# A change to a kernel

A Trainium2 kernel in Tile. Each change is traced through the code before it is run; then its result is given, and at the end why.

## The inputs

From the reference program:

~~~python
D_MODEL = 1024
BATCH = 1
SEQ = 256
DEPTH = 2
CTX_LEN = 256
GRID_W = 64
DA_HEADS = 6
DA_DIM = 32
DA_VDIM = 2 * DA_DIM
MLA_HEADS = 6
MLA_NOPE = 64
MLA_ROPE = 32
MLA_VDIM = 64
MLA_Q_RANK = 256
MLA_KV_RANK = 128
RET_HEADS = 4
RET_DIM = 64
RET_CHUNK = 128
DA_WIDTH = DA_HEADS * DA_VDIM
MLA_WIDTH = MLA_HEADS * MLA_VDIM
RET_WIDTH = RET_HEADS * RET_DIM
MIX_WIDTH = DA_WIDTH + MLA_WIDTH + RET_WIDTH
IN_SPLIT_SIZES = (DA_HEADS * 2 * DA_DIM, DA_HEADS * 2 * DA_DIM, DA_HEADS * DA_VDIM,
                  MLA_Q_RANK, MLA_KV_RANK, MLA_ROPE,
                  RET_WIDTH, RET_WIDTH, RET_WIDTH, RET_WIDTH)
IN_COLS = sum(IN_SPLIT_SIZES)
ATTN_ROT_DIM = 32
ROPE_BASE = 10000.0
Q_BLOCK = 128
N_EXPERTS = 16
N_GROUPS = 4
EXPERTS_PER_GROUP = N_EXPERTS // N_GROUPS
TOPK_GROUP = 1
TOP_K = 2
D_EXPERT = 512
ROUTED_SCALE = 1.0
N_MOD = 6
ALPHA = (2 * DEPTH) ** 0.25
BETA = (8 * DEPTH) ** -0.25
LN_EPS = 1e-5
RMS_EPS = 1e-6
~~~

The reference program's inputs, by name, type and shape:

~~~text
x: float32 [1, 256, 1024]
c: float32 [1, 1024]
ctx: float32 [1, 256, 1024]
c_ctx: float32 [1024]
w_ada: float32 [2, 1024, 6144]
b_ada: float32 [2, 6144]
w_in: float32 [2, 1024, 2592]
da_lambda: float32 [2, 4, 32]
da_subln: float32 [2, 64]
mla_q_norm: float32 [2, 256]
mla_w_uq: float32 [2, 256, 576]
mla_kv_norm: float32 [2, 128]
mla_w_ukv: float32 [2, 128, 768]
ret_decay_f: float32 [2, 4]
ret_decay_b: float32 [2, 4]
w_out: float32 [2, 1024, 1024]
ln1_g: float32 [2, 1024]
ln1_b: float32 [2, 1024]
router_w: float32 [1024, 16]
router_b: float32 [16]
exp_w1: float32 [2, 16, 1024, 512]
exp_w3: float32 [2, 16, 1024, 512]
exp_w2: float32 [2, 16, 512, 1024]
ln2_g: float32 [2, 1024]
ln2_b: float32 [2, 1024]
~~~

## The kernel

This version passes the check below. Parts that the changes do not touch are left out, as marked.

~~~python
import math
from contextlib import ExitStack
import numpy as np
import concourse.bass as bass
import concourse.tile as tile
from concourse import mybir
F32 = mybir.dt.float32
F32R = mybir.dt.float32r
BF = mybir.dt.bfloat16
I32 = mybir.dt.int32
AF = mybir.ActivationFunctionType
ALU = mybir.AluOpType
AX = mybir.AxisListType
# ... lines 14 to 17 left out
LN_EPS = 1e-5
# ... lines 19 to 89 left out
    slots = np.array([s for plan in PLANS for s in sum(plan, [])])
# ... lines 91 to 100 left out
        self.tiles = {}
# ... lines 102 to 104 left out
    def add_ring(self, pool, bufs, tag, limit, halves=False, most=None):
# ... lines 106 to 159 left out
def build(tc, x_in, ctx_in, wada, win, wout, wexp, wqkv, rw, prm_in, bro_in, lnr, cst_in, out, dbg=None):
# ... lines 161 to 163 left out
    V, A = Engine(nc.vector, load, "V"), Engine(nc.scalar, load, "A")
    G, T, S = nc.gpsimd, nc.tensor, nc.sync
# ... lines 166 to 179 left out
        for _, w in CHUNKS:
# ... lines 181 to 232 left out
    cp = es.enter_context(tc.tile_pool(name="cp", bufs=1))
    ring = es.enter_context(tc.tile_pool(name="ring", bufs=1))
    hlp = es.enter_context(tc.tile_pool(name="hlp", bufs=4))
# ... lines 236 to 254 left out
    ident = C("ident")
    eps_l = cp.tile([128, 1], F32, name="eps_l")
    V.memset(eps_l, LN_EPS)
    one = cp.tile([128, 1], F32, name="one")
    V.memset(one, 1.0)
    mean_of = cp.tile([128, 1], F32, name="mean_of")
    V.memset(mean_of, 1.0 / 1024)
    tab = cp.tile([128, 1], F32, name="tab")
# ... lines 263 to 265 left out
    def copy(out, in_, eng=None):
        if eng is None:
            n = int(np.prod(out.shape[1:]))
            eng = "A" if load["A"] + n / 1.2 + 170 < load["V"] + n / 0.96 + 70 else "V"
        if eng == "A":
            A.copy(out, in_)
        else:
            V.tensor_copy(out, in_)
    def level():
        load["A"] = load["V"] = 0.0
    def acc():
        return ps.tile([128, 512], F32, tag="acc", name="acc", bufs=2)
    def tpb():
        return ps.tile([128, 512], F32, tag="tp", name="tp", bufs=2)
    def sbig():
        return ps.tile([128, 1024], F32, tag="s", name="s", bufs=2)
# ... lines 282 to 288 left out
        T.matmul(o, lhsT=lh, rhs=rh, start=start, stop=False, skip_group_check=True)
        T.matmul(o, lhsT=lh, rhs=rl, start=False, stop=False, skip_group_check=True)
        T.matmul(o, lhsT=ll, rhs=rh, start=False, stop=stop, skip_group_check=True)
# ... lines 292 to 312 left out
        A.activation(t1, t1, AF.Exp, scale=-1.0)
        V.tensor_scalar_add(t2, t1, 1.0)
        A.activation(t3, t2, AF.Ln)
        V.tensor_scalar(ueq, t2, 1.0, None, op0=ALU.is_equal)
# ... lines 317 to 332 left out
    modT = [cp.tile([128, 6, 8, 2], F32, name=f"modT{l}") for l in range(2)]
# ... lines 334 to 374 left out
        tp = tpb()
# ... lines 376 to 395 left out
    def spread(dst, src, q0, scale=1.0):
# ... lines 397 to 411 left out
    class Norm:
        def __init__(self, pool, n, bufs=2):
            self.st = pool.tile([128, n, 2, 6], F32, tag="bst", name="bst", bufs=bufs)
            self.mv = pool.tile([128, n, 2], F32, tag="bmv", name="bmv", bufs=bufs)
# ... lines 416 to 419 left out
        def finish(self, shift):
            mv, rs = self.mv, self.rs
# ... lines 422 to 446 left out
            h = p.tile([128, 8, w], F32R, tag="A", name=nm + "H")
# ... lines 448 to 478 left out
    def attention(l, mx, at, hH, hL, mix):
# ... lines 480 to 482 left out
        tiles = range(NT)
# ... lines 484 to 556 left out
        kT = mx.tile([96, 6, 512], F32, tag="A", name="kT")
# ... lines 558 to 632 left out
        sums = at.tile([128, NT, 16], F32, name="sums")
# ... lines 634 to 636 left out
        def mean_square(b):
            sq = at.tile([128, 512], F32, tag="w5", name="sq", bufs=3)
# ... lines 639 to 684 left out
                KK = [hlp.tile([128, 2, 512], F32R, tag="wh", name="KK") for _ in range(2)]
# ... lines 686 to 710 left out
        def da(b, s):
# ... lines 712 to 714 left out
            for hd in range(2):
                row_ = 2 * b + hd
# ... lines 717 to 755 left out
        dx = hlp.tile([128, 2, 512], F32, tag="wh", name="dx")
# ... lines 757 to 766 left out
        for d_, (lp, lgx, tab, pc) in enumerate(((lpf, lgf, "cp1", "rp"), (lpb, lgb, "cm", "p"))):
            for p_ in range(2):
                A.activation(XI[:, d_, p_], C(tab), AF.Exp, scale=lp[:, p_:p_ + 1])
            A.activation(zeta[:, d_], lgx, AF.Exp, scale=C(pc))
            A.activation(cd[:, d_], lp, AF.Exp, scale=128.0)
# ... lines 772 to 774 left out
        for dst, src, c0 in ((rkT, zkv, 0), (rqT, zqg, 0), (gT, zqg, 256)):
            for p_ in range(2):
                tp = tpb()
                for i in tiles:
                    T.transpose(tp[:, 128 * i:128 * i + 128], src[:, i, c0 + 128 * p_:c0 + 128 * p_ + 128], ident)
                copy(dst[:, p_, :], tp[:, :W])
# ... lines 781 to 783 left out
        for d_ in range(2):
            for p_ in range(2):
                G.tensor_tensor(qx[d_][:, p_].rearrange("p (i t) -> p i t", t=128),
                                rqT[:, p_].rearrange("p (i t) -> p i t", t=128),
                                XI[:, d_, p_].unsqueeze(1).to_broadcast([128, NT, 128]), op=ALU.mult)
        U = at.tile([128, 6, 2, 128], F32, name="U", tag="U")
        jobs = [(0, 2), (0, 3), (1, 3), (1, 2), (0, 0), (1, 1)]
        for n, (d_, i) in enumerate(jobs):
            kz = at.tile([128, 4, 64], F32, tag="tok", name="kz", bufs=3)
            G.tensor_tensor(kz, zkv[:, i, 0:256].rearrange("p (h d) -> p h d", d=64),
                            zeta[:, d_, :].unsqueeze(2).to_broadcast([128, 4, 64]), op=ALU.mult)
            o = acc()
# ... lines 796 to 798 left out
            V.scalar_tensor_tensor(U[:, n], o[:, :256].rearrange("p (a b) -> p a b", a=2), 64.0,
                                   C("blk").unsqueeze(1).to_broadcast([128, 2, 128]), op0=ALU.mult, op1=ALU.mult)
# ... lines 801 to 803 left out
        for p_ in range(2):
            cf, cb_ = cd[:, 0, p_:p_ + 1], cd[:, 1, p_:p_ + 1]
            V.scalar_tensor_tensor(ST[:, 0, p_], U[:, 0, p_], cf, U[:, 1, p_], op0=ALU.mult, op1=ALU.add)
            V.scalar_tensor_tensor(ST[:, 1, p_], U[:, 2, p_], cb_, U[:, 3, p_], op0=ALU.mult, op1=ALU.add)
            V.scalar_tensor_tensor(ST[:, 2, p_], ST[:, 0, p_], cf, U[:, 4, p_], op0=ALU.mult, op1=ALU.add)
            V.scalar_tensor_tensor(ST[:, 3, p_], ST[:, 1, p_], cb_, U[:, 5, p_], op0=ALU.mult, op1=ALU.add)
# ... lines 810 to 812 left out
        for i in tiles:
# ... lines 814 to 816 left out
            o = sbig()
# ... lines 818 to 825 left out
        for p_ in range(2):
            o = acc()
            for i in tiles:
                oc = o[:, 128 * i:128 * i + 128]
                first = True
                for d_, st in ((0, sf), (1, sb_)):
                    if i in st:
                        T.matmul(oc, lhsT=st[i][:, p_], rhs=qx[d_][:, p_, 128 * i:128 * i + 128],
                                 start=first, stop=False, skip_group_check=True)
                        first = False
                for e in range(2):
                    T.matmul(oc[64 * e:64 * e + 64], lhsT=zkv[:, i, 256 + 128 * p_ + 64 * e:320 + 128 * p_ + 64 * e],
                             rhs=AR[i][:, 2 * e + p_], start=False, stop=True, skip_group_check=True)
            copy(mix[:, 6 + p_, :], o[:, :W])
            mean_square(6 + p_)
            G.tensor_tensor(mix[:, 6 + p_, :], mix[:, 6 + p_, :], gT[:, p_, :], op=ALU.mult)
            fill(1)
        sc_mla = 96 ** -0.5
        def mla(hp, s):
            nk = 512 if s == 0 else 256
            ATs = []
            for e in range(2):
                h = 2 * hp + e
                o = sbig()
# ... lines 850 to 860 left out
                for qt in range(2):
                    A.activation(P[:, qt, :nk], v[:, qt], AF.Exp, bias=mxv[:, qt:qt + 1], scale=sc_mla,
                                 accum_out=sums[:, 2 * s + qt, 10 + h:11 + h])
# ... lines 864 to 869 left out
        for hp in range(3):
# ... lines 871 to 876 left out
            else:
                V.reciprocal(Rr[:, :, 8 + 2 * hp:10 + 2 * hp], sums[:, :, 8 + 2 * hp:10 + 2 * hp])
# ... lines 879 to 884 left out
        V.reciprocal(Rr[:, :, 14:16], sums[:, :, 14:16])
# ... lines 886 to 888 left out
    def second_norm(l):
        xT, x2 = x1t["T"][:, 0], x1t["t"]
        for k in range(8):
            V.tensor_scalar(xT[:, k], xT[:, k], gains("ln2g", l)[:, k:k + 1], gains("ln2b", l)[:, k:k + 1], op0=ALU.mult,
                            op1=ALU.add)
        for i in range(2):
            for n in range(2):
                tp = tpb()
                for k in range(4):
                    T.transpose(tp[:, 128 * k:128 * k + 128], xT[:, 4 * n + k, 128 * i:128 * i + 128], ident)
                copy(x2[:, i, 512 * n:512 * n + 512], tp)
    mixer = Mix(0)
    at_stack = ExitStack()
    at = at_stack.enter_context(tc.tile_pool(name="at0", bufs=1, side="right"))
# ... lines 903 to 915 left out
    for l in range(DEPTH):
# ... lines 917 to 919 left out
        tiles = range(NT)
        ns = 1 if last else 2
        if l:
            at_stack = ExitStack()
            at = at_stack.enter_context(tc.tile_pool(name=f"at{l}", bufs=1, side="right"))
# ... lines 925 to 937 left out
        for b in by_time:
            copy(mH[:, b, :], mix[:, b, :])
# ... lines 940 to 946 left out
        lnp = lns.enter_context(tc.tile_pool(name=f"lnp{l}", bufs=1))
# ... lines 948 to 964 left out
        tp = tpb()
        for s in range(ns):
            for a in range(2):
                G.tensor_tensor(rws[:, s, :, 16 * a:16 * a + 16], rwt, rt_of[l][:, 1 + a, s].unsqueeze(2).to_broadcast([128, 8, 16]),
                                op=ALU.mult)
            for k in range(8):
                T.matmul(tp[:, 32 * s:32 * s + 32], lhsT=one.to_broadcast([128, 128]), rhs=rws[:, s, k],
                         start=(k == 0), stop=(k == 7), skip_group_check=True)
        V.tensor_copy(csum.rearrange("p s c -> p (s c)"), tp[:, :32 * ns])
        lgt = acc()
        lgs = lnp.tile([128, NT, 16], F32, name="lgs")
        rbs = ExitStack()
        for i in tiles:
            st = i // 2
            m2r, gpr, bpr = rowt[3 * st:3 * st + 3]
# ... lines 980 to 982 left out
            xT = lnp.tile([128, 8, 128], F32, tag="xT", name="xT", bufs=2)
            halves = [slice(512 * n, 512 * n + 512) for n in range(2)]
            os_ = []
            for n in range(2):
                o = acc() if n else sbig()[:, 0:512]
# ... lines 988 to 1007 left out
            for n, c in enumerate(halves):
                tn = lnp.tile([128, 512], F32, tag="tn", name="tn", bufs=3)
                V.tensor_mul(tn, os_[n], m2r[:, c])
                V.scalar_tensor_tensor(xn[:, c], xn[:, c], ALPHA, tn, op0=ALU.mult, op1=ALU.add)
                tp = tpb()
                for k in range(4):
                    T.transpose(tp[:, 128 * k:128 * k + 128], xn[:, 512 * n + 128 * k:512 * n + 128 * k + 128], ident)
                A.copy(xT[:, 4 * n:4 * n + 4, :], tp.rearrange("p (k t) -> p k t", t=128))
                for k in range(4 * n, 4 * n + 4):
                    T.matmul(lgt[:, 16 * i:16 * i + 16], lhsT=xT[:, k, :], rhs=rws[:, st, k, 0:16], start=(k == 0),
                             stop=(k == 7), skip_group_check=True)
                nrm.half(0, n, xn[:, c])
            mean, rs, shift = nrm.finish(True)[0]
            lg_ = lgs[:, i]
            V.scalar_tensor_tensor(lg_, csum[:, st, 0:16], mean, lgt[:, 16 * i:16 * i + 16], op0=ALU.mult, op1=ALU.subtract)
            V.tensor_scalar(lg_, lg_, rs, -1.0, op0=ALU.mult, op1=ALU.mult)
            V.tensor_tensor(lg_, lg_, csum[:, st, 16:32], op=ALU.add)
            if i == NT - 1:
                A.activation(tab, rs, AF.Sigmoid)
            A.activation(xn, xn, AF.Identity, bias=shift, scale=rs)
            for c, eng in zip(halves, (V, G)):
                eng.tensor_tensor(h2[:, c], xn[:, c], gpr[:, c], op=ALU.mult)
                eng.tensor_tensor(h2[:, c], h2[:, c], bpr[:, c], op=ALU.add)
# ... lines 1031 to 1035 left out
        def small(name, shape, dt=F32):
            return rp_.tile([128] + shape, dt, name=name)
        scr = small("scr", [NT, 16])
        A.activation(scr, lgs, AF.Sigmoid)
        if not last:
            xT = x1t["T"]
            ab = lnp.tile([128, 2, 8], F32, name="ab")
            for a, g in enumerate(("ln1g", "ln1b")):
                V.tensor_scalar_mul(ab[:, a], gains(g, l), ALPHA)
            for k in range(8):
                tp = tpb() if k % 2 else sbig()[:, 0:512]
                for i in tiles:
                    T.transpose(tp[:, 128 * i:128 * i + 128], x1[:, i, 128 * k:128 * k + 128], ident)
                A.activation(xT[:, :, k], tp.rearrange("p (s t) -> p s t", s=2), AF.Identity, bias=ab[:, 1, k:k + 1],
                             scale=ab[:, 0, k:k + 1])
# ... lines 1051 to 1054 left out
        V.tensor_tensor(cho, scr, B("rb")[:, None, :].to_broadcast([128, NT, 16]), op=ALU.add)
# ... lines 1056 to 1066 left out
        V.tensor_tensor(g2, g2, g3, op=ALU.max)
# ... lines 1068 to 1070 left out
        def first_max(v, desc, n, outm):
            V.reduce_max(r1, v, axis=AX.X)
            V.tensor_tensor(outm, v, r1.unsqueeze(2).to_broadcast([128, NT, n]), op=ALU.is_equal)
            V.tensor_tensor(outm, outm, desc[:, None, :].to_broadcast([128, NT, n]), op=ALU.mult)
            V.reduce_max(r1, outm, axis=AX.X)
            V.tensor_tensor(outm, outm, r1.unsqueeze(2).to_broadcast([128, NT, n]), op=ALU.is_equal)
# ... lines 1077 to 1080 left out
        gb = gm.rearrange("p i g -> p (i g)").unsqueeze(2).to_broadcast([128, NT * 4, 4])
        V.tensor_tensor(cmv, cho.rearrange("p i (g e) -> p (i g) e", e=4), gb, op=ALU.mult)
        gneg = small("gneg", [NT * 4])
        V.tensor_scalar(gneg, gm.rearrange("p i g -> p (i g)"), 1e30, -1e30, op0=ALU.mult, op1=ALU.add)
        V.tensor_tensor(cmv, cmv, gneg.unsqueeze(2).to_broadcast([128, NT * 4, 4]), op=ALU.add)
# ... lines 1086 to 1088 left out
        V.scalar_tensor_tensor(cm, o1, -2e30, cm, op0=ALU.mult, op1=ALU.add)
# ... lines 1090 to 1094 left out
        pp = acc()
        for i in tiles:
            T.matmul(pp[:, 16 * i:16 * i + 16], lhsT=tri_b, rhs=seb[:, i, :], start=True, stop=(i == 0),
                     skip_group_check=True)
            for j in range(i):
                T.matmul(pp[:, 16 * i:16 * i + 16], lhsT=ones_b, rhs=seb[:, j, :], start=False, stop=(j == i - 1),
                         skip_group_check=True)
        for j in tiles:
            T.matmul(pp[:, 16 * NT:16 * NT + 16], lhsT=ones_b, rhs=seb[:, j, :], start=(j == 0), stop=(j == NT - 1))
        per_expert = small("pos1", [NT, 16])
        V.scalar_tensor_tensor(per_expert, pp[:, :16 * NT].rearrange("p (i e) -> p i e", e=16), 1.0, se, op0=ALU.add,
# ... lines 1106 to 1108 left out
        def on_tiles(pos, p):
            n = pos.shape[2]
            def bc(name):
                return CL(name)[:, None, 0:n].to_broadcast([128, NT, n])
# ... lines 1113 to 1115 left out
            V.scalar_tensor_tensor(pos, p, -1.0, t, op0=ALU.add, op1=ALU.add)
# ... lines 1117 to 1119 left out
        V.scalar_tensor_tensor(key, pp[:, 16 * NT:16 * NT + 16], 16.0, C("keya"), op0=ALU.mult, op1=ALU.add)
# ... lines 1121 to 1124 left out
        V.tensor_tensor(s256, key.unsqueeze(1).to_broadcast(bc3), key.unsqueeze(2).to_broadcast(bc3), op=ALU.is_gt)
        V.reduce_sum(rank, s256, axis=AX.X)
        V.tensor_tensor(slot_of, rank.unsqueeze(1).to_broadcast(bc3), CL("srank").unsqueeze(2).to_broadcast(bc3),
                        op=ALU.is_equal)
        def by_slot(dst, src):
            V.tensor_tensor(s256, slot_of, src.unsqueeze(1).to_broadcast(bc3), op=ALU.mult)
            V.reduce_sum(dst, s256, axis=AX.X)
# ... lines 1132 to 1135 left out
        _, regs = nc.values_load_multi_w_load_instructions(
            eidi[0:1, 0:16], engines=[mybir.EngineType.SP], min_val=0, max_val=NE - 1,
            skip_runtime_bounds_check_because="the numbers of the sixteen experts")
        slot_expert.update({(l, s): r for s, r in enumerate(regs)})
# ... lines 1140 to 1144 left out
        for i in tiles:
# ... lines 1146 to 1148 left out
        ex = exs.enter_context(tc.tile_pool(name=f"ex{l}", bufs=1))
# ... lines 1150 to 1152 left out
        def gates_of():
            V.tensor_mul(gt, scr, se)
            den = small("den", [NT])
            V.reduce_sum(den, gt, axis=AX.X)
            V.reciprocal(den, den)
            V.tensor_tensor(gt, gt, den.unsqueeze(2).to_broadcast([128, NT, 16]), op=ALU.mult)
        def tiles_beyond():
            nxf = small("nxf", [1])
            V.reduce_sum(nxf, VX.rearrange("p m e -> p (m e)"), axis=AX.X)
            nxi = small("nxi", [1], I32)
            V.tensor_copy(nxi, nxf)
            return nc.values_load(nxi[0:1, 0:1], min_val=0, max_val=16 * NM,
                                  skip_runtime_bounds_check_because="at most so many tiles for each expert")
        def next_beyond():
# ... lines 1167 to 1170 left out
            V.reduce_max(xr, wxf, axis=AX.X)
# ... lines 1172 to 1174 left out
            V.reduce_sum(eo, wx.rearrange("p m e -> p e m"), axis=AX.X)
            xs_ = small("xs", [16])
            xb = small("xb", [1])
            V.reduce_sum(xs_[:, :NM], wx, axis=AX.X)
            V.tensor_mul(xs_[:, :NM], xs_[:, :NM], C("iota")[:, 1:NM + 1])
            V.reduce_sum(xb, xs_[:, :NM], axis=AX.X)
# ... lines 1181 to 1184 left out
            V.reduce_sum(ef, xs_, axis=AX.X)
# ... lines 1186 to 1188 left out
            V.tensor_tensor(t16, posm, eo[:, None, :].to_broadcast([128, NT, 16]), op=ALU.mult)
            V.reduce_sum(pj, t16, axis=AX.X)
            V.tensor_scalar(pj, pj, xb, None, op0=ALU.subtract)
            V.tensor_tensor(t16, gts[:, :, :, 0], eo[:, None, :].to_broadcast([128, NT, 16]), op=ALU.mult)
            gj = small("gj", [NT, 2])
            V.reduce_sum(gj[:, :, 0], t16, axis=AX.X)
# ... lines 1195 to 1200 left out
        def beyond_products(xo, ei, yy, halves_of_tile):
            e_reg = nc.values_load(ei[0:1, 0:1], engines=[mybir.EngineType.SP], min_val=0, max_val=NE - 1,
                                   skip_runtime_bounds_check_because="the number of one of the sixteen experts")
            hh = sbig()
            uo = ex.tile([128, 512], F32, tag="u", name="uo", bufs=2)
            for c in range(6):
# ... lines 1207 to 1214 left out
                if c == 3:
# ... lines 1216 to 1218 left out
                    tp = tpb()
                    for k in range(4):
                        T.transpose(tp[:, 128 * k:128 * k + 128], uo[:, 128 * k:128 * k + 128], ident)
                    V.tensor_copy(xo[0], tp.rearrange("p (k t) -> p k t", t=128))
                if c >= 4:
                    for k in range(2):
                        kk = 2 * (c - 4) + k
                        for n in range(2):
                            T.matmul(yy[:, 512 * n:512 * n + 512], lhsT=xo[0][:, kk, :],
                                     rhs=wt[k][:, 512 * n:512 * n + 512], start=(kk == 0),
                                     stop=(kk == 3), skip_group_check=True)
        halves = [slice(512 * n, 512 * n + 512) for n in range(2)]
        plan = PLANS[l]
        NX = len(plan)
# ... lines 1233 to 1238 left out
        def ones_at(t):
            Os[t] = []
            for i in tiles:
                O = rp_.tile([128, 128], F32, tag="O", name="O", bufs=2 * NT)
                for n, s in enumerate(slots_of(l, t)):
# ... lines 1244 to 1246 left out
                    else:
                        V.scalar_tensor_tensor(O, C("iota"), pos, O, op0=ALU.is_equal, op1=ALU.add)
                Os[t].append(O)
        def sums_at(o, O, of):
            for i in tiles:
                T.matmul(o, lhsT=O[i], rhs=of(i), start=(i == 0), stop=(i == NT - 1), skip_group_check=True)
        def gates_at(t, O, o):
# ... lines 1254 to 1256 left out
            def take(dst):
                for n, (_, p0, np_) in enumerate(plan[t]):
                    V.tensor_copy(dst[p0:p0 + np_], o[p0:p0 + np_, 2 * n:2 * n + 1])
            return take
        def transposed_ones(dst, O):
            tp = tpb()
            for i in tiles:
                T.transpose(tp[:, 128 * i:128 * i + 128], O[i], ident)
            copy(dst, tp[:, 0:W])
        def mm6(ops, start, stop, order):
            same = ops[0][0] is ops[1][0]
            for j, ps_ in enumerate(order):
                for n, (o, lh, ll, rh, rl) in enumerate(ops):
                    T.matmul(o, lhsT=ll if ps_ == 2 else lh, rhs=rl if ps_ == 1 else rh,
                             start=start and j == 0 and not (same and n), stop=stop and j == 2 and not (same and not n),
                             skip_group_check=True)
        PF = 512
        def wsplit(raw):
            h = hlp.tile([128, 1024], F32R, tag="wh", name="wh")
            lo = hlp.tile([128, 1024], F32R, tag="wl", name="wl")
            A.copy(h, raw)
            c = 1024 - PF
            V.tensor_tensor(lo[:, :c], raw[:, :c], h[:, :c].bitcast(F32), op=ALU.subtract)
            G.tensor_tensor(lo[:, c:], raw[:, c:], h[:, c:].bitcast(F32), op=ALU.subtract)
            return h, lo
        def up(t, between):
            o = sbig()
            x = xs_of.pop(t)
            for c in range(4):
# ... lines 1286 to 1295 left out
                else:
                    for c2 in range(2):
                        raw = ws.take()
                        for q in range(2):
                            kk = 4 * (c % 2) + 2 * c2 + q
                            for r0, r1, e in groups(t):
                                T.matmul(o[r0:r1, halves[c // 2]], lhsT=x[:, kk, r0:r1], rhs=raw[e][:, halves[q]],
                                         start=(kk == 0), stop=(kk == 7), skip_group_check=True)
# ... lines 1304 to 1306 left out
            u = ex.tile([128, 512], F32, tag="u", name="u", bufs=2)
# ... lines 1308 to 1311 left out
        def hidden(t):
            u = us[t]
            tp = tpb()
            for k in range(4):
                T.transpose(tp[:, 128 * k:128 * k + 128], u[:, 128 * k:128 * k + 128], ident)
            uH = ex.tile([128, 4, 128], F32R, tag="uH", name="uH", bufs=2)
            d = uH.rearrange("p k t -> p (k t)")
            if len(plan[t]) == 1:
                uL = ex.tile([128, 4, 128], F32R, tag="uL", name="uL", bufs=2)
                A.copy(d, tp)
                V.tensor_sub(uL.rearrange("p k t -> p (k t)"), tp, d.bitcast(F32))
                us[t] = uH, uL
            else:
                copy(d.bitcast(F32), tp)
                us[t] = uH[:].bitcast(F32)
        def down(t, between=((),) * 4, final=None):
            o = sbig()
            u = us.pop(t)
            if len(plan[t]) == 1:
                uH, uL = u
                for kk in range(4):
# ... lines 1333 to 1335 left out
                    mm6([(o[:, halves[n]], uH[:, kk, :], uL[:, kk, :], h[:, halves[n]], lo[:, halves[n]])
# ... lines 1337 to 1341 left out
            else:
                for kk in range(4):
                    raw = ws.take()
                    for n in range(2):
                        for r0, r1, e in groups(t):
                            T.matmul(o[r0:r1, halves[n]], lhsT=u[:, kk, r0:r1], rhs=raw[e][:, halves[n]],
                                     start=(kk == 0), stop=(kk == 3), skip_group_check=True)
# ... lines 1349 to 1352 left out
            for n in range(2):
                yH = ex.tile([128, 512], F32R, tag="yH", name="yH", bufs=2)
                yL = ex.tile([128, 512], F32R, tag="yL", name="yL", bufs=2)
                src = o[:, halves[n]]
                if final is not None:
                    ym = ex.tile([128, 512], F32, tag="u", name="ym", bufs=2)
                    V.tensor_mul(ym, src, final[:, halves[n]])
                    src = ym
                A.copy(yH, src)
# ... lines 1362 to 1370 left out
        for i in tiles:
            for x in (first_two, gts):
                G.tensor_scalar(x[:, i, :, 1], C("p").to_broadcast([128, x.shape[2]]), 1.0, 128.0 * i + 1.0, op0=ALU.mult,
                                op1=ALU.add)
        V.tensor_copy(first_two[:, :, :, 0], gt[:, :, 0:2])
        def at_slots():
            by_slot(cnt, pp[:, 16 * NT:16 * NT + 16])
            for i in tiles:
# ... lines 1379 to 1382 left out
            V.tensor_tensor(end, end, cnt, op=ALU.add)
            for m in range(NM):
                V.tensor_scalar(VX[:, m, :], end, 128.0 * (m + 1), None, op0=ALU.is_gt)
        if last:
            at_slots()
            f = x1t["f"]
            G.memset(f, 0.0)
            gains1 = ex.tile([16, 128], F32, name="gains1")
            for n in range(2):
                nc.scalar.dma_start(gains1[8 * n:8 * n + 8], lnr[n, l].rearrange("(k c) -> k c", c=128))
            def first_gain(which, op):
                lr = ex.tile([128, 1024], F32, name="lr")
                spread(lr, gains1, 8 * which, ALPHA)
                for i in tiles:
                    G.tensor_tensor(x1[:, i, :], x1[:, i, :], lr, op=op)
            def pick(dst, O):
                for k2 in range(2):
                    tp = tpb()
                    for kk in range(4):
                        k = 4 * k2 + kk
                        for i in tiles:
                            T.matmul(tp[:, 128 * kk:128 * kk + 128], lhsT=h2a[:, i, 128 * k:128 * k + 128], rhs=O[i],
                                     start=(i == 0), stop=(i == NT - 1), skip_group_check=True)
                    copy(dst[:, 4 * k2:4 * k2 + 4, :].rearrange("p k t -> p (k t)"), tp)
            def dispatch(j):
                xs_of[j] = ex.tile([128, 8, 128], F32, tag="x", name="x", bufs=2)
                pick(xs_of[j], Os[j])
            def to_tokens(j):
# ... lines 1411 to 1414 left out
                gates_at(j, O, acc())(gms[j])
            def combine(j, n, dst):
                yH, yL = ys_of[j][n]
                for i in tiles:
                    oc = acc()
                    OT = OTs[j][:, 128 * i:128 * i + 128]
                    T.matmul(oc, lhsT=OT, rhs=yH, start=True, stop=False, skip_group_check=True)
                    T.matmul(oc, lhsT=OT, rhs=yL, start=False, stop=True, skip_group_check=True)
                    d = dst(i)[:, halves[n]]
                    V.tensor_add(d, d, oc)
            def combines(j):
                return [lambda n=n: combine(j, n, lambda i: f[:, i]) for n in range(2)]
# ... lines 1427 to 1435 left out
            m5r = ex.tile([128, 1024], F32, name="m5r")
            spread(m5r, rows_of[l], 48)
            with tc.manual_schedule(engines=only_pe):
                for j in range(1, NX):
# ... lines 1440 to 1444 left out
                    if j + 1 < NX:
                        ones_at(j + 1)
                    up(j, steps)
                    if j in (2, 4):
                        first_gain(j // 2 - 1, (ALU.mult, ALU.add)[j // 2 - 1])
                    if j + 1 < NX:
# ... lines 1451 to 1453 left out
                hidden(NX - 1)
                first, second = combines(NX - 2)
                def so_far():
                    for i in tiles:
                        for c in halves:
                            G.tensor_tensor(f[:, i, c], f[:, i, c], m5r[:, c], op=ALU.mult)
                            G.tensor_tensor(x1[:, i, c], x1[:, i, c], f[:, i, c], op=ALU.add)
                down(NX - 1, [[first], [second, so_far], [], []], m5r)
                for n in range(2):
                    combine(NX - 1, n, lambda i: x1[:, i])
# ... lines 1464 to 1467 left out
            for _ in range(3):
                ws.drop_ring()
            with tc.For_i(0, tiles_beyond(), 1):
                ei, pj, gj = next_beyond()
                gp = acc()
                O = [ones_beyond(i, pj) for i in tiles]
                for i in tiles:
                    T.transpose(gp[:, 128 * i:128 * i + 128], O[i], ident)
# ... lines 1476 to 1478 left out
                ot = ex.tile([128, 512], F32, tag="u", name="ot", bufs=2)[:, 0:W]
                V.tensor_copy(ot, gp[:, 0:W])
                xo = ex.tile([128, 8, 128], F32, name="xo", tag="x", bufs=2)
                pick(xo, O)
                yy = sbig()
                beyond_products((xo[:, 0:4], xo[:, 4:8]), ei, yy, from_ring)
                for n in range(2):
                    yo = ex.tile([128, 512], F32, tag="yH", name="yo", bufs=2)
                    V.scalar_tensor_tensor(yo, yy[:, halves[n]], gpl, m5r[:, halves[n]], op0=ALU.mult, op1=ALU.mult)
                    for i in tiles:
                        oc = acc()
                        T.matmul(oc, lhsT=ot[:, 128 * i:128 * i + 128], rhs=yo, start=True, stop=True)
                        V.tensor_add(x1[:, i, halves[n]], x1[:, i, halves[n]], oc)
            for i in tiles:
                nrm = Norm(ex, 1)
                for c in halves:
                    nrm.half(0, c.start // 512, x1[:, i, c])
                mean, rs, shift = nrm.finish(False)[0]
                for c in halves:
                    r = x1[:, i, c]
                    V.scalar_tensor_tensor(r, r, mean, g2r[:, c], op0=ALU.subtract, op1=ALU.mult)
                    V.scalar_tensor_tensor(r, r, rs, b2r[:, c], op0=ALU.mult, op1=ALU.add)
                    (S if i else nc.scalar).dma_start(out[128 * i:128 * i + 128, c], r)
            rbs.close()
        else:
            tmpi = small("tmpi", [1])
            NXG = 3
            xg = [ex.tile([128, 1024], F32, name=f"xg{n}", tag=f"xg{n}") for n in range(NXG)]
            for t in xg:
                A.activation(t.rearrange("p (a b) -> p a b", b=128), ident.unsqueeze(1).to_broadcast([128, 8, 128]),
                             AF.Copy, scale=0.0)
            def gather(x, ll):
                gi = rp_.tile([128, 1], I32, tag="gi", name="gi", bufs=4)
                V.tensor_scalar(tmpi, ll[:, 1:2], 0.0, BIG, op0=ALU.is_equal, op1=ALU.mult)
                V.scalar_tensor_tensor(gi, ll[:, 1:2], -1.0, tmpi, op0=ALU.add, op1=ALU.add)
                G.indirect_dma_start(out=x, out_offset=None, in_=h2d[:, :],
                                     in_offset=bass.IndirectOffsetOnAxis(ap=gi, axis=0),
                                     bounds_check=W - 1, oob_is_err=False)
            def lists(t):
                ll = acc()
                take = gates_at(t, Os[t], ll)
                gather(xg[t % NXG], ll)
                gms[t] = rp_.tile([128, 1], F32, tag="gp", name="gp", bufs=NXG + 2)
                take(gms[t])
            def to_tokens(t):
                OTs[t] = rp_.tile([128, W], F32R, tag="OT", name="OT", bufs=NXG + 3)
                transposed_ones(OTs[t], Os.pop(t))
            def place(dst, x, ll=None):
                for g in range(2):
                    tp = tpb()
                    for k in range(4):
                        T.transpose(tp[:, 128 * k:128 * k + 128], x[:, 512 * g + 128 * k:512 * g + 128 * k + 128], ident)
                    d = dst[:, 4 * g:4 * g + 4, :].rearrange("p k t -> p (k t)")
                    A.copy(d, tp)
                    if ll is not None:
                        V.tensor_sub(ll[:, 4 * g:4 * g + 4, :].rearrange("p k t -> p (k t)"), tp, d.bitcast(F32))
            def tokens(t):
                xH = ex.tile([128, 8, 128], F32R, tag="xH", name="xH")
                if len(plan[t]) == 1:
                    xL = ex.tile([128, 8, 128], F32R, tag="xL", name="xL")
                    place(xH, xg[t % NXG], xL)
                    xs_of[t] = xH, xL
# ... lines 1541 to 1556 stand in the diff
                return [hlp.tile([128, 1024], F32R, tag=t, name="wo")[:].bitcast(F32) for t in ("wh", "wl")]
            def combines(t):
                return [[lambda k=k: combine(t, k) for k in (2 * q, 2 * q + 1)] for q in range(4)]
            level()
            with tc.manual_schedule(engines=only_pe):
                for t in range(2):
                    ones_at(t)
                    lists(t)
                ws.pump(after=gms[1])
                for t in range(2):
                    to_tokens(t)
                at_slots()
                ones_at(2)
                lists(2)
                to_tokens(2)
                tokens(0)
                for t in range(NX):
                    steps = combines(t - 2) if t > 1 else [[] for _ in range(4)]
                    if t:
                        steps[0].insert(0, lambda t=t: hidden(t - 1))
                    if t + NXG < NX:
                        ones_at(t + NXG)
                    up(t, steps)
                    if t + 1 < NX:
                        tokens(t + 1)
                    more = [[], [lambda t=t: lists(t + NXG)], [], [lambda t=t: to_tokens(t + NXG)]]
                    if t + NXG >= NX:
                        more = [[]] * 4
                    if t:
                        down(t - 1, more)
                    else:
                        for x in sum(more, []):
                            x()
                hidden(NX - 1)
            with tc.For_i(0, tiles_beyond(), 1):
                ei, pj, gj = next_beyond()
                O = [rp_.tile([128, 128], F32, tag="O", name="O", bufs=2 * NT) for _ in tiles]
                for i in tiles:
                    V.tensor_scalar(O[i], C("iota"), pj[:, i:i + 1], None, op0=ALU.is_equal)
                ll = acc()
                sums_at(ll[:, 0:2], O, lambda i: gj[:, i])
                gather(xg[0], ll)
                gpl = small("gpl", [1])
                V.tensor_copy(gpl, ll[:, 0:1])
                ot = rp_.tile([128, W], F32R, tag="OT", name="ot", bufs=NXG + 3)[:].bitcast(F32)
                transposed_ones(ot, O)
                xo = ex.tile([128, 8, 128], F32R, tag="xH", name="xo")[:].bitcast(F32)
                place(xo, xg[0])
                yy = sbig()
                beyond_products((xo[:, 0:4], xo[:, 4:8]), ei, yy, from_hlp)
                yo = ex.tile([128, 8, 128], F32R, tag="xL", name="yo")[:].bitcast(F32)
                V.tensor_scalar_mul(yo, yy.rearrange("p (k c) -> p k c", c=128), gpl)
                for k in range(8):
# ... lines 1610 to 1647 stand in the diff
                stats.append(r)
            rbs.close()
            mixer = Mix(l + 1)
            hH, hL = mixer.pair("h", 512)
            for s in range(2):
                c = slice(256 * s, 256 * s + 256)
                for g in range(4):
                    x = xT[:, s, 2 * g:2 * g + 2]
                    for a, op in ((0, ALU.mult), (1, ALU.add)):
                        (G if g % 2 and a else V).tensor_tensor(x, x, stats[s][:, a:a + 1].to_broadcast([128, 2, 256]), op=op)
                    hf = tile2(("u", "uH", "uL")[g % 3], "hf")
                    for kk in range(2):
                        k = 2 * g + kk
                        A.activation(hf[:, kk], x[:, kk], AF.Identity, bias=hsc[:, 1, k, s:s + 1], scale=hsc[:, 0, k, s:s + 1])
                    A.copy(hH[:, 2 * g:2 * g + 2, c], hf)
                    for kk in range(2):
                        k = 2 * g + kk
                        (G if kk else V).tensor_tensor(low(hL, k)[:, 0, c], hf[:, kk], hH[:, k, c].bitcast(F32),
                                                       op=ALU.subtract)
        exs.close()
        hps.close()
    es.close()
_IN = ["x_in", "ctx_in", "wada", "win", "wout", "wexp", "wqkv", "rw", "prm", "bro", "lnr", "cst"]
def layout(i):
    a = {k: np.asarray(v) for k, v in i.items()}
    c = np.ascontiguousarray
    r = {}
    r["x_in"] = c(a["x"].reshape(256, 1024))
    r["ctx_in"] = c(a["ctx"].reshape(256, 1024))
    r["wada"] = c(a["w_ada"].reshape(2, 8, 128, 3, 2048).transpose(0, 3, 1, 2, 4))
    parts = []
    for l in range(2):
        w = a["w_in"][l]
        p = []
        for name, n in CHUNKS:
            m = np.concatenate([w[:, lo:hi] for lo, hi in CHUNK_COLS[name]], axis=1)
# ... lines 1684 to 1690 left out
    r["wexp"] = np.concatenate([e1, e3, e2], axis=2)
    wq = a["mla_w_uq"].reshape(2, 2, 128, 576).transpose(0, 2, 1, 3).reshape(2, 128, 1152)
    wkv = a["mla_w_ukv"].reshape(2, 128, 6, 2, 64).transpose(0, 1, 3, 2, 4).reshape(2, 128, 768)
    r["wqkv"] = np.concatenate([wq, wkv], axis=2)
# ... lines 1695 to 1697 left out
    dec = np.stack([a["ret_decay_f"], a["ret_decay_b"]], axis=1)
    lgp = np.repeat(dec.reshape(8, 2), 64, axis=1).T
    r["prm"] = c(np.concatenate([
        cols(a["c"], 8), cols(a["c_ctx"], 8), np.concatenate([a["da_subln"].T] * 2, axis=0),
        cols(a["mla_q_norm"], 4), cols(a["mla_kv_norm"], 2), lgp, cols(a["ln1_g"], 16), cols(a["ln1_b"], 16),
        cols(a["ln2_g"], 16), cols(a["ln2_b"], 16), cols(a["b_ada"], 96)], axis=1))
# ... lines 1704 to 1718 left out
~~~

## The check

Each version is built for the chip and then run in the instruction-level simulator with its race detector on. The run must end, and the outputs must be finite and agree with the reference within bounds. A version can fail by a data race, a semaphore race, a deadlock, NaN or inf, wrong values, a read of memory that it has not written, or a refusal by the build. The simulator fills memory that was never written with NaN and refuses most reads of bytes that still belong to an earlier tile. Tile gives a tile its slot at its first write; tiles of one tag take their slots in the order in which the code first writes them, while other ready work may be reordered; a deadlock over slots is found when the kernel is built.

## Change 1, to the kernel above

~~~diff
--- before.py
+++ after.py
@@ -1541,16 +1541,21 @@
                 else:
                     xs_of[t] = xH[:].bitcast(F32)
                     place(xs_of[t], xg[t % NXG])
-            def add_to_stream(k, oc):
+            def add_to_stream(k, oc, share=False):
                 for s in range(2):
+                    if share and s:
+                        t = tile2("uL", "t")[:, 0]
+                        A.activation(t, oc[:, 256:512], AF.Copy, scale=modT[l][:, 5, k, 1:2])
+                        G.tensor_tensor(xT[:, 1, k], xT[:, 1, k], t, op=ALU.add)
+                        continue
                     V.scalar_tensor_tensor(xT[:, s, k], oc[:, 256 * s:256 * s + 256], modT[l][:, 5, k, s:s + 1],
                                            xT[:, s, k], op0=ALU.mult, op1=ALU.add)
-            def combine(t, k):
+            def combine(t, k, share=False):
                 c = slice(128 * (k % 4), 128 * (k % 4) + 128)
                 oc = acc()
                 for n, y in enumerate(ys_of[t][k // 4]):
                     T.matmul(oc, lhsT=y[:, c], rhs=OTs[t], start=(n == 0), stop=(n == 1), skip_group_check=True)
-                add_to_stream(k, oc)
+                add_to_stream(k, oc, share)
             def tile2(tag, name):
                 return ex.tile([128, 2, 256], F32, tag=tag, name=name, bufs=2)
             def from_hlp():
@@ -1610,38 +1615,56 @@
                     oc = acc()
                     T.matmul(oc, lhsT=yo[:, k], rhs=ot, start=True, stop=True)
                     add_to_stream(k, oc)
-            st = sbig()
+            means = [tpb()[:, 0:256] for _ in range(2)]
+            sums = {}
+            def stats_of(s, k):
+                x = xT[:, s, k]
+                T.matmul(means[s], lhsT=mean_of.to_broadcast([128, 128]), rhs=x, start=(k == 0), stop=(k == 7),
+                         skip_group_check=True)
+                if k == 0:
+                    sums[s] = ex.tile([128, 256], F32, name=f"sums{s}")
+                sq = tile2("uH", "sq")[:, 0] if k else sums[s]
+                A.activation(sq, x, AF.Square)
+                if k:
+                    (G if s else V).tensor_tensor(sums[s], sums[s], sq, op=ALU.add)
             with tc.manual_schedule(engines=only_pe):
                 down(NX - 1, combines(NX - 2))
                 for k in range(8):
-                    combine(NX - 1, k)
-                    last_sq = tile2("uL" if k % 2 else "uH", "sq").rearrange("p s t -> p (s t)")
-                    A.activation(last_sq, xT[:, :, k], AF.Square)
-                    for n, x in enumerate((xT[:, :, k], last_sq.rearrange("p (s t) -> p s t", s=2))):
-                        for i in tiles:
-                            T.matmul(st[:, 8 * k + 2 * i + n:8 * k + 2 * i + n + 1], lhsT=x[:, i // 2, 128 * (i % 2):128 * (i % 2) + 128],
-                                     rhs=mean_of, start=True, stop=True, skip_group_check=True)
+                    combine(NX - 1, k, True)
+                    if k:
+                        stats_of(0, k - 1)
+                stats_of(0, 7)
+                for k in range(8):
+                    stats_of(1, k)
             for _ in range(2):
                 ws.drop_ring()
             ws.rings[0]["limit"] = 10 ** 9
             ws.known = marks["known", 1]
             ws.pump()
-            A.activation(tab, last_sq[:, 0:1], AF.Sqrt, bias=eps_l, scale=0.0)
-            mv = small("mv", [4, 2])
-            ab_ = small("ab_", [2, 4])
-            V.reduce_sum(mv.rearrange("p i a -> p (i a)"), st[:, 0:64].rearrange("p (k j) -> p j k", j=8), axis=AX.X)
-            V.tensor_tensor(ab_[:, 0], mv[:, :, 0], mv[:, :, 0], op=ALU.mult)
-            V.scalar_tensor_tensor(ab_[:, 0], mv[:, :, 1], LN_EPS, ab_[:, 0], op0=ALU.add, op1=ALU.subtract)
-            V.reciprocal(ab_[:, 0], ab_[:, 0])
-            A.activation(ab_[:, 0], ab_[:, 0], AF.Sqrt)
-            V.scalar_tensor_tensor(ab_[:, 1], mv[:, :, 0], -1.0, ab_[:, 0], op0=ALU.mult, op1=ALU.mult)
+            A.activation(tab, sums[0][:, 0:1], AF.Sqrt, bias=eps_l, scale=0.0)
             stats = []
+            st = sbig()
             for s in range(2):
-                tp = tpb()
+                row_ = small(f"mean{s}", [256])
+                A.copy(row_[0:1], means[s][0:1])
+                o = st[:, 512 * s:512 * s + 4]
+                for i in range(2):
+                    c = slice(128 * i, 128 * i + 128)
+                    T.matmul(o[:, i:i + 1], lhsT=row_[0:1, c], rhs=one[0:1], start=True, stop=True, skip_group_check=True)
+                    T.matmul(o[:, 2 + i:3 + i], lhsT=sums[s][:, c], rhs=mean_of, start=True, stop=True, skip_group_check=True)
+                mv = small(f"mv{s}", [4])
+                ab_ = small(f"ab{s}", [2, 2])
+                V.tensor_copy(mv, o)
+                V.tensor_tensor(ab_[:, 0], mv[:, 0:2], mv[:, 0:2], op=ALU.mult)
+                V.scalar_tensor_tensor(ab_[:, 0], mv[:, 2:4], LN_EPS, ab_[:, 0], op0=ALU.add, op1=ALU.subtract)
+                V.reciprocal(ab_[:, 0], ab_[:, 0])
+                A.activation(ab_[:, 0], ab_[:, 0], AF.Sqrt)
+                V.scalar_tensor_tensor(ab_[:, 1], mv[:, 0:2], -1.0, ab_[:, 0], op0=ALU.mult, op1=ALU.mult)
+                tp = acc()
                 for a in range(2):
                     for i in range(2):
                         c = 256 * a + 128 * i
-                        T.matmul(tp[:, c:c + 128], lhsT=ab_[:, a, 2 * s + i:2 * s + i + 1].to_broadcast([128, 128]), rhs=ident,
+                        T.matmul(tp[:, c:c + 128], lhsT=ab_[:, a, i:i + 1].to_broadcast([128, 128]), rhs=ident,
                                  start=True, stop=True, skip_group_check=True)
                 r = tile2("yH", "r")
                 A.copy(r.rearrange("p a t -> p (a t)"), tp)
~~~

### Trace

1. The hunks, in order.
   - `add_to_stream` and `combine` gain `share`. With it, stream 1 goes through a "uL" tile written by ScalarE and added into `xT[:, 1, k]` by GpSimd.
   - `st = sbig()` before the block becomes `means`, two tiles of tag "tp". `sums` and `stats_of` are new, with two [128, 256] tiles in `ex` and "uH" tiles for the squares.
   - The last eight combines now run with `share` and call `stats_of`.
   - The table preload reads `sums[0]`. `mv` and `ab_` become per-stream, `row_` is new, `st = sbig()` moves down, and the broadcast tile comes from `acc()` instead of `tpb()`.

2. PSUM slots. "acc" has 2 × 1 bank, "tp" 2 × 1 and "s" 2 × 2, which makes eight. `means` takes both "tp" slots, each at its first write: `means[0]` in `stats_of(0, 0)` and `means[1]` in `stats_of(1, 0)`. Does anything between those writes and `A.copy(row_[0:1], means[s][0:1])` need a third "tp" tile? `hidden(NX - 1)` and the body of the loop over further tiles are written before `means`. `combine` takes `acc()`, and the printed part of `down` takes `sbig()`. The stats loop now has `tp = acc()`, so the one later request that would have met a held slot is gone. Both `means` tiles end at their copies, before the next mixer. Lines 1333 to 1335, 1337 to 1341 and 1349 to 1352 of `down` are not shown, but `down` is written before `means` receives a first write.

3. The `share` path, k = 0. Two matmuls fill `oc` (512 columns, one bank). VectorE reads columns 0:256, and ScalarE reads 256:512 for `A.activation(t, oc[:, 256:512], AF.Copy, scale=modT[l][:, 5, k, 1:2])`. Can two engines reading one bank collide? The Trainium skill's PSUM page says that two reads in one bank and quadrant do collide, disjoint columns included. Both reads name one tile, however, and Tile orders two engines within one bank of one tensor.

4. Operands of that path. ScalarE takes a [128, 1] scale pointer, and the source is PSUM. `t` is [128, 256], the first half of a [128, 2, 256] tile: 2 KiB, the size of the earlier "uL" tile. GpSimd then reads `t` and `xT[:, 1, k]`, both in SBUF, so no PSUM operand reaches it. The values are oc·mod + xT, as in the replaced fused form. The name `t` is local to `add_to_stream`, and `tile2` is defined before the first call.

5. Slots along the combines.
   - k = 0 and k = 1 take the two "acc" slots. k = 2 waits for VectorE and ScalarE to read k = 0, and neither read needs anything from k = 2.
   - `t` of k = 2 waits for the GpSimd addition of k = 0, which needs only its own `t`.
   - PE order is combine 0, combine 1, `stats_of(0, 0)`, combine 2, and so on to combine 7, `stats_of(0, 6)`, `stats_of(0, 7)`, then stream 1. `stats_of(0, k - 1)` needs the VectorE update of k - 1, whose `oc` was filled earlier on PE.
   - A hidden tile of `NX - 1` in "uH" or "uL" is read by `down`, earlier on PE, so the new tiles can take its slot afterwards. No cycle appears.

6. `stats_of(s, k)`. At k = 0, `sq` is `sums[s]` itself, so the Square writes all 256 columns before any addition reads them. For k = 1..7, `sq` is a "uH" half written by ScalarE, and VectorE (s = 0) or GpSimd (s = 1) adds it. Could successive GpSimd additions read stale partitions? Every core rereads only its own sixteen partitions, as the access is elementwise on equal partitions, and Tile emits the wait of each addition on the one before. Eight squares enter each sum.

7. The mean group: `start=(k == 0)`, `stop=(k == 7)` over one bank. Other groups run between its matmuls. The skill states that a first matmul clears bits over the bank it writes only. `oc` lies in "acc" banks and `means[1]` in the other "tp" bank, and within `means[s]` no second group opens. The stationary operand is a broadcast 1/1024, so every output row holds the mean for 256 tokens. `one.to_broadcast([128, 128])` is used in the same way above.

8. Does stream 1 see finished data? `stats_of(1, k)` reads `xT[:, 1, k]` after the GpSimd write in program order, and Tile emits that wait. The old block read `xT[:, :, k]` right after its combine; every new read still follows the write of its own slice.

9. After the block. The preload reads `sums[0][:, 0:1]`, complete and finite, with scale 0.0 and bias `eps_l`. `row_` is [128, 256] but only partition 0 is written. Is an unwritten row read? The one reader is `lhsT=row_[0:1, c]`, against `rhs=one[0:1]`: K = 1, M = 128, N = 1. That output is the token's mean in column i. Columns 2 + i are `sums[s][:, c]` transposed against 1/1024, the mean square.

10. `o = st[:, 512 * s:512 * s + 4]`: s = 0 is in the first bank of the "s" tile, s = 1 in the second. The four matmuls each have `start=True` on disjoint columns. Later starts clear bits, not data, and nothing accumulates. `V.tensor_copy(mv, o)` reads exactly the four written columns.

11. Arithmetic. `mv[:, 0:2]` are means and `mv[:, 2:4]` mean squares. `ab_[:, 0]` becomes mean², then (mean square + eps) − mean², reciprocal, square root; `ab_[:, 1]` is −mean·rstd. Shapes are all [128, 2]. The old index `2 * s + i` becomes `i` in a per-stream tile. Columns `256 * a + 128 * i` cover 0 to 511, and the copy to `r` keeps the order that the later reader uses: `stats[s][:, a:a + 1]`.

12. Names and space. `sums` is a new cell in `build`; `attention` has its own local. `row_` and `o` are read only after assignment. New bytes per partition are 2 × 1024 for `sums0` and `sums1` and 2 × 1024 for `mean0` and `mean1`, about 4 KiB. The `mv` and `ab_` data stay the same at 64 bytes, before padding. The pools' totals and the ring's size are in lines left out, so no sum can be formed.

13. Weighing. No value, order or slot fault emerged. The riskiest new access is holding both "tp" banks through the statistics, and `tp = acc()` closes it. The split read of `oc` by two engines is closed by bank ordering inside one tile. The remaining doubt is the 4 KiB of new SBUF, which the printed lines cannot settle. The forecast is a pass.

Verdict before the run: it passes the check (chance of passing: 77 in 100).

### Result

The version passed the check.

## Why change 1 passed

A near version deadlocked:

~~~text
DeadlockException: Deadlock detected!
Tile wh_7067 (needed by I-7069, InstTensorCopy from kernel.py::158) is waiting for a slot of tag 'wh' (without tag= or offset=, a tile's tag is its name) of pool 'hlp' (bufs=4); all of that tag's slots are held by wh_6984, wh_6988, wh_6994, wh_6998.
Tile w150_7075 (needed by I-7076, InstDMACopy from kernel.py::135) is waiting for a slot of tag 'w' of pool 'ring' (bufs=3); all of that tag's slots are held by w147_6858, w148_6992, w149_7002.
Tile sums_6760 (needed by I-6761, InstTensorTensor from kernel.py::158) is waiting for a slot of tag 'sums0' of pool 'ex0' (bufs=1); all of that tag's slots are held by sums_6748.
[cut]
~~~

From that version to this one:

~~~diff
--- before.py
+++ after.py
@@ -1622,12 +1622,10 @@
                 T.matmul(means[s], lhsT=mean_of.to_broadcast([128, 128]), rhs=x, start=(k == 0), stop=(k == 7),
                          skip_group_check=True)
-                sq = tile2("uH", "sq")[:, 0]
+                if k == 0:
+                    sums[s] = ex.tile([128, 256], F32, name=f"sums{s}")
+                sq = tile2("uH", "sq")[:, 0] if k else sums[s]
                 A.activation(sq, x, AF.Square)
-                if k == 0:
-                    sums[s] = sq
-                else:
-                    new = ex.tile([128, 256], F32, tag=f"sums{s}", name="sums")
-                    (G if s else V).tensor_tensor(new, sums[s], sq, op=ALU.add)
-                    sums[s] = new
+                if k:
+                    (G if s else V).tensor_tensor(sums[s], sums[s], sq, op=ALU.add)
             with tc.manual_schedule(engines=only_pe):
                 down(NX - 1, combines(NX - 2))
~~~

The easiest place to break was the running sum of squares. The near version asked for a new tile at each k above 0, with `new = ex.tile([128, 256], F32, tag=f"sums{s}", name="sums")`. It then added `sums[s]` into it.

At k = 1 the old sum is the "uH" square, so the first `sums0` tile finds a free slot. At k = 2 the addition writes a second `sums0` tile and reads the first.

The message gives that tag bufs=1: `sums_6760`, needed by I-6761 (an InstTensorTensor), waits while `sums_6748` holds the slot. That slot could be freed only after its last reader, which is likely I-6761 itself. An instruction that needs the slot of its own operand can never start. The "wh" and "w" waits in the message are likely downstream of this stalled chain.

The passing version makes one tile per stream, at k == 0: `sums[s] = ex.tile([128, 256], F32, name=f"sums{s}")`. ScalarE fills it there, and every later step runs `tensor_tensor(sums[s], sums[s], sq, op=ALU.add)`. Output and input are the same tile, so no second slot is requested. The rule, from Tile's slot behaviour and the message, is that a tile takes its slot at its first write and keeps it until its last use, read or write, is done.

On a chip. No chip run of this version is shown, and a pass in the simulator leaves that open.

The trace in hindsight. The forecast was right. Step 6 comes nearest: it saw that at k = 0 `sq` is `sums[s]` itself and that later squares are added to it, but it checked values and partitions, not slots.

Step 2 is false in "the one later request that would have met a held slot": at s = 0, `A.copy(row_[0:1], means[s][0:1])` is written before `tp`, and it is the last read of `means[0]`, so that slot frees without anything later. Step 13 therefore credits `tp = acc()` with closing a risk that the copy already closed.

Step 12 left the SBUF total open; its 4 KiB recounts (four tiles of 1024 bytes), and the result settles that it fits. Step 2 left hidden parts of `down` open; no deadlock arose there.

To carry over. When a running sum is rewritten, check whether each step asks for a new tile of a tag with bufs=1 while its own instruction still reads the previous tile; adding in place into one tile avoids the wait.
